# A change to a kernel

A Trainium2 kernel in Tile for eight cores. Each change is traced through the code before it is run; then its result is given, and at the end why.

## The inputs

From the reference program:

~~~python
D_MODEL = 2048
BATCH = 1
SEQ = 256
DEPTH = 1
CHUNK = 64
D_MIX = D_MODEL
HEAD_DIM = 128
LRU_HEADS = 6
D_LRU = LRU_HEADS * HEAD_DIM
CONV_A = 4
LRU_C = 8.0
CONV_GROUPS = 4
D_CONV = CONV_GROUPS * HEAD_DIM
CONV_B = 3
SB_HEADS = 6
D_SB = SB_HEADS * HEAD_DIM
Q_BLOCK = 128
IN_SPLIT_SIZES = (D_LRU, D_LRU, D_CONV, D_CONV, D_CONV, D_SB, D_SB, D_SB)
D_IN = 2 * D_LRU + 3 * D_CONV + 3 * D_SB
N_GROUPS = 4
EXPERTS_PER_GROUP = 8
N_EXPERTS = N_GROUPS * EXPERTS_PER_GROUP
TOP_K = 2
D_EXPERT = 512
ROW_BLOCK = 128
EPS = 1e-6
kernel_name = 'hymba_style_rglru_shortconv_stickbreak_hiermoe'
_drawn_inputs = setup_float32
def setup_float32(seed: int = 0) -> dict:
    key = jax.random.key(0)
    ks = jax.random.split(key, 24)
    f32 = jnp.float32
    nrm = lambda k, shape, sc: jax.random.normal(k, shape, f32) * sc
    u = jax.random.uniform(ks[9], (DEPTH, D_LRU), f32, minval=0.9, maxval=0.999)
    sig = u ** (1.0 / LRU_C)
    lam = jnp.log(sig) - jnp.log1p(-sig)
    return {
        'x': jax.random.normal(ks[0], (BATCH, SEQ, D_MODEL), f32),
        'norm_mix': 1.0 + nrm(ks[1], (DEPTH, D_MODEL), 0.1),
        'w_in': nrm(ks[2], (DEPTH, D_MODEL, D_IN), D_MODEL ** -0.5),
        'conv_a_w': nrm(ks[3], (DEPTH, CONV_A, D_LRU), CONV_A ** -0.5),
        'conv_a_b': nrm(ks[4], (DEPTH, D_LRU), 0.02),
        'lru_wa': nrm(ks[5], (DEPTH, LRU_HEADS, HEAD_DIM, HEAD_DIM), HEAD_DIM ** -0.5),
        'lru_ba': nrm(ks[6], (DEPTH, D_LRU), 0.02),
        'lru_wx': nrm(ks[7], (DEPTH, LRU_HEADS, HEAD_DIM, HEAD_DIM), HEAD_DIM ** -0.5),
        'lru_bx': nrm(ks[8], (DEPTH, D_LRU), 0.02),
        'lru_lam': lam,
        'conv_b_w': nrm(ks[10], (DEPTH, CONV_B, D_CONV), CONV_B ** -0.5),
        'q_norm': 1.0 + nrm(ks[11], (DEPTH, HEAD_DIM), 0.1),
        'k_norm': 1.0 + nrm(ks[12], (DEPTH, HEAD_DIM), 0.1),
        'mix_norm': 1.0 + nrm(ks[13], (DEPTH, D_MIX), 0.1),
        'w_out': nrm(ks[14], (DEPTH, D_MIX, D_MODEL), D_MIX ** -0.5),
        'norm_ffn': 1.0 + nrm(ks[15], (DEPTH, D_MODEL), 0.1),
        'w_router_group': nrm(ks[16], (DEPTH, D_MODEL, N_GROUPS), D_MODEL ** -0.5),
        'b_router_group': nrm(ks[17], (DEPTH, N_GROUPS), 0.01),
        'w_router_expert': nrm(ks[18], (DEPTH, D_MODEL, N_EXPERTS), D_MODEL ** -0.5),
        'b_router_expert': nrm(ks[19], (DEPTH, N_EXPERTS), 0.01),
        'w_gate': nrm(ks[20], (DEPTH, N_EXPERTS, D_MODEL, D_EXPERT), D_MODEL ** -0.5),
        'w_up': nrm(ks[21], (DEPTH, N_EXPERTS, D_MODEL, D_EXPERT), D_MODEL ** -0.5),
        'w_down': nrm(ks[22], (DEPTH, N_EXPERTS, D_EXPERT, D_MODEL), D_EXPERT ** -0.5),
    }
def setup_float32(seed=0):
    import zlib
    import numpy as np
    out = dict(_drawn_inputs(seed))
    spreads = {}
    factors = {'lru_ba': 8.0, 'lru_bx': 8.0, 'b_router_group': 8.0, 'b_router_expert': 4.225}
    for name, (base, spread) in spreads.items():
        noise = np.random.default_rng([zlib.crc32(name.encode()), seed]).standard_normal(out[name].shape)
        drawn = base * np.exp(spread * noise) if base else spread * noise
        out[name] = __import__('jax').numpy.asarray(drawn.astype(out[name].dtype))
    for name, factor in factors.items():
        out[name] = (out[name] * factor).astype(out[name].dtype)
    return out
def setup_inputs():
    return {k: jnp.asarray(v).astype(jnp.bfloat16) for k, v in setup_float32(0).items()}
~~~

## The kernel

This version passes the check below.

~~~python
import numpy as np
import concourse.bass as bass
from concourse import mybir
BF = mybir.dt.bfloat16
F32 = mybir.dt.float32
F16 = mybir.dt.float16
ACT = mybir.ActivationFunctionType
OP = mybir.AluOpType
AX = mybir.AxisListType
EN = mybir.EngineType
GROUP = [list(range(8))]
D, T, C, CP = 2048, 256, 48, 64
EPS = 1e-6
NEG = -30000.0
def input_shard_spec():
    eight = ("core_a", "core_b", "hbm")
    return {
        "w_gate": (None, eight, None, None),
        "w_up": (None, eight, None, None),
        "w_down": (None, eight, None, None),
        "w_out": (None, None, eight),
        "w_router_group": (None, eight, None),
        "w_router_expert": (None, eight, None),
    }
def kernel(tc, ins, outs):
    nc = tc.nc
    out = outs[0]
    V, S, P, G = nc.vector, nc.scalar, nc.tensor, nc.gpsimd
    def rows(ap, n):
        return ap.rearrange("(a b) -> a b", b=n)
    with tc.sbuf_pool(name="wp", bufs=9) as wp, tc.sbuf_pool(name="cp", bufs=1) as cp, tc.psum_pool(
        name="ps", bufs=4
    ) as ps:
        mxg = tc.sbuf_pool(name="mx", bufs=1)
        mx = tp = mxg.__enter__()
        def wslot(name):
            return wp.tile([128, 8192], BF, name=name, tag="w")
        def psa(shape, dt=F32, name="pa"):
            return ps.tile(shape, dt, name=name, tag="a")
        def psb(shape, dt=F32, name="pb"):
            return ps.tile(shape, dt, name=name, tag="b")
        order = tc.manual_schedule(engines={EN.PE, EN.Activation, EN.DVE, EN.Pool})
        order.__enter__()
        def within(v, hi):
            return nc.s_assert_within(v, 0, hi, skip_runtime_bounds_check_because="the core index is in range(8)")
        role, pids = {}, {}
        for eng, key in ((V, EN.DVE), (P, EN.PE), (G, EN.Pool), (S, EN.Activation)):
            pids[key] = eng.snap(eng.partition_id())
            role[key] = eng.snap(within(2 - pids[key] // 3, 2))
        tc.switch_hint(role, 3, "role")
        idb = cp.tile([128, 128], BF, name="idb")
        idh = cp.tile([128, 128], F16, name="idh")
        idf = cp.tile([128, 128], F32, name="idf")
        xh = wslot("xh")
        xt = xh[:, 0:4096].rearrange("p (t d) -> p t d", t=2)
        hT = xh[:, 4096:8192].bitcast(F16).rearrange("p (k t) -> p k t", k=16)
        for tt in range(2):
            for h in range(2):
                nc.sync.dma_start(out=xt[:, tt, h * 1024 : (h + 1) * 1024], in_=ins["x"][0, tt * 128 : (tt + 1) * 128, h * 1024 : (h + 1) * 1024])
        nm = cp.tile([16, 128], BF, name="nm")
        prm = cp.tile([26, 128], BF, name="prm")
        apid, gpid = pids[EN.Activation], pids[EN.Pool]
        spid = nc.sync.partition_id()
        sa, sb, so_ = spid // 3, spid // 6, (spid % 3) * 256
        offs = [
            so_ - sa * 3072 + sb * 4608 + 3072,
            so_ - sa * 3072 + sb * 4352 + 3840,
            so_ - sa * 1024 + 4608,
        ]
        offs = [within(o, 5376 - 256) for o in offs]
        winA, winB = wslot("winA"), wslot("winB")
        wv = [
            (winA if j < 2 else winB)[:, (j % 2) * 4096 : (j % 2 + 1) * 4096].rearrange("p (k c) -> p k c", k=16)
            for j in range(3)
        ]
        def win(j, h, eng, offs):
            eng.dma_start(
                out=wv[j][:, h * 8 : h * 8 + 8, :],
                in_=ins["w_in"][0, h * 1024 : h * 1024 + 1024, bass.ds(offs[j], 256)].rearrange("(k p) c -> p k c", p=128),
            )
        lw = mx.tile([128, 2, 2, 128], BF, name="lw")
        for j in range(2):
            win(j, 0, nc.sync, offs)
            win(j, 1, nc.sync, offs)
        wrb = mx.tile([128, 2, 36], BF, name="wrb")
        nc.sync.dma_start(out=wrb[:, :, 0:4], in_=ins["w_router_group"][0].rearrange("(p k) f -> p k f", p=128))
        nc.sync.dma_start(out=wrb[:, :, 4:36], in_=ins["w_router_expert"][0].rearrange("(p k) f -> p k f", p=128))
        nfo = mx.tile([128, 2], BF, name="nfo")
        nc.sync.dma_start(out=nfo[:], in_=ins["norm_ffn"][0, bass.ds(spid * 256, 256)].rearrange("(p k) -> p k", p=128))
        brw = cp.tile([1, 36], BF, name="brw")
        nc.sync.dma_start(out=brw[:, 0:4], in_=ins["b_router_group"][0:1, :])
        nc.sync.dma_start(out=brw[:, 4:36], in_=ins["b_router_expert"][0:1, :])
        prf = cp.tile([16, 128], BF, name="prf")
        nc.sync.dma_start(out=prf[:], in_=rows(ins["norm_ffn"][0, :], 128))
        wo = winB[:, 4096:8192].rearrange("p (c f) -> p c f", c=16)
        yg = mx.tile([128, 8, 512], F16, name="yg")
        w_out = ins["w_out"][0].rearrange("(c p) f -> p c f", p=128)
        for h in range(4):
            nc.sync.dma_start(out=wo[:, h * 4 : h * 4 + 4, :], in_=w_out[:, h * 4 : h * 4 + 4, :])
        stream = []
        def paced(o, i):
            ins_ = nc.sync.dma_start(out=o, in_=i)
            stream.append(ins_)
            if len(stream) > 4:
                tc.add_manual_dep(
                    ins_.ins,
                    stream[-5].ins.name,
                    mybir.DependencyInfo(mybir.DependencyClass.Sync, mybir.DependencyReason.DATA),
                    reason="pace",
                )
        gw, uw, dw = [], [], []
        for e in range(4):
            for lst, n in ((gw, "w_gate"), (uw, "w_up")):
                w = wslot(f"{n}{e}")
                wr = w[:].rearrange("p (k f) -> p k f", k=16)
                src = ins[n][0, e].rearrange("(k p) f -> p k f", p=128)
                for c in range(8):
                    paced(wr[:, c * 2 : c * 2 + 2, :], src[:, c * 2 : c * 2 + 2, :])
                lst.append(wr)
        for n in range(4):
            w = wslot(f"w_down{n}")
            wr = w[:].rearrange("p (e k f) -> p e k f", e=4, k=4)
            nh = 2 if n == 3 else 1
            for h in range(nh):
                w_ = 512 // nh
                for e in range(4):
                    src = ins["w_down"][0, e, :, n * 512 + h * w_ : n * 512 + (h + 1) * w_].rearrange("(k p) f -> p k f", p=128)
                    for c in range(2 // nh):
                        k0, k1 = c * 2 * nh, (c + 1) * 2 * nh
                        paced(wr[:, e, k0:k1, h * w_ : (h + 1) * w_], src[:, k0:k1, :])
            dw.append(wr)
        onesb = cp.tile([128, 128], BF, name="onesb")
        nones = cp.tile([128, 128], BF, name="nones")
        epsT = cp.tile([128, 1], F32, name="epsT")
        tiny = cp.tile([128, 1], F32, name="tiny")
        tri = cp.tile([128, 128], BF, name="tri")
        negU = cp.tile([128, 128], BF, name="negU")
        nmT = cp.tile([128, 16], F32, name="nmT")
        ss = cp.tile([128, 2, 2], F32, name="ss")
        rst = cp.tile([128, 2], F32, name="rst")
        xres = mx.tile([128, 2, 256], BF, name="xres")
        xs = yg[:].rearrange("p a b -> p (a b)").rearrange("p (t d) -> p t d", t=2)
        def begin():
            nc.scalar.dma_start(out=nm[:], in_=rows(ins["norm_mix"][0, :], 128))
            S.preload_act_table_set("natural_log_exp_and_others")
            ao_ = (apid % 3) * 256
            nc.scalar.dma_start(out=prm[0:8, :], in_=ins["conv_a_w"][0, :, bass.ds(ao_, 256)].rearrange("k (h c) -> k h c", h=2))
            nc.scalar.dma_start(out=prm[8:10, :], in_=rows(ins["conv_a_b"][0, bass.ds(ao_, 256)], 128))
            G.memset(idh[:], 0.0)
            G.affine_select(out=idh[:], in_=idh[:], pattern=[[-1, 128]], compare_op=OP.not_equal, fill=1.0, base=0, channel_multiplier=1)
            ga_, gb_, go_ = gpid // 3, gpid // 6, (gpid % 3) * 256
            for i, n in enumerate(["lru_lam", "lru_ba", "lru_bx"]):
                nc.gpsimd.dma_start(out=prm[10 + 2 * i : 12 + 2 * i, :], in_=rows(ins[n][0, bass.ds(go_, 256)], 128))
            nc.gpsimd.dma_start(out=prm[16:22, :], in_=ins["conv_b_w"][0, :, bass.ds((gpid // 7) * 256, 256)].rearrange("k (h c) -> k h c", h=2))
            nc.gpsimd.dma_start(out=prm[22:23, :], in_=ins["q_norm"][0:1, :])
            nc.gpsimd.dma_start(out=prm[23:24, :], in_=ins["k_norm"][0:1, :])
            nc.gpsimd.dma_start(out=prm[24:26, :], in_=rows(ins["mix_norm"][0, bass.ds(within(go_ - ga_ * 1280 + gb_ * 2048 + 1280, 2048 - 256), 256)], 128))
            V.memset(onesb[:], 1.0)
            V.memset(nones[:], -1.0)
            V.memset(epsT[:], EPS)
            V.memset(tiny[:], 1e-19)
            V.tensor_copy(idb[:], idh[:])
            V.tensor_copy(idf[:], idh[:])
            G.affine_select(out=tri[:], in_=onesb[:], pattern=[[1, 128]], compare_op=OP.is_gt, fill=0.0, base=0, channel_multiplier=-1)
            G.affine_select(out=negU[:], in_=nones[:], pattern=[[-1, 128]], compare_op=OP.is_ge, fill=0.0, base=0, channel_multiplier=1)
            npT = psa([128, 16], BF, name="nmT_ps")
            P.transpose(npT[:], nm[:], idb[0:16, 0:16])
            V.tensor_copy(nmT[:], npT[:])
            for tt in range(2):
                for h in range(2):
                    S.activation(out=xs[:, tt, h * 1024 : (h + 1) * 1024], in_=xt[:, tt, h * 1024 : (h + 1) * 1024], func=ACT.Square, accum_out=ss[:, tt, h : h + 1])
                V.tensor_tensor(out=ss[:, tt, 0:1], in0=ss[:, tt, 0:1], in1=ss[:, tt, 1:2], op=OP.add)
                S.activation(out=rst[:, tt : tt + 1], in_=ss[:, tt, 0:1], func=ACT.Ln, scale=1.0 / D, bias=epsT[:])
                S.activation(out=rst[:, tt : tt + 1], in_=rst[:, tt : tt + 1], func=ACT.Exp, scale=-0.5)
                V.tensor_scalar(out=xs[:, tt, :], in0=xt[:, tt, :], scalar1=rst[:, tt : tt + 1], scalar2=None, op0=OP.mult)
            for q in range(8):
                tt, kq = q // 4, q % 4
                pt = (psa if q % 2 else psb)([128, 4, 128], F16, name="xT_ps")
                for kk in range(4):
                    P.transpose(pt[:, kk, :], xs[:, tt, (kq * 4 + kk) * 128 : (kq * 4 + kk + 1) * 128], idh[:])
                if q % 4 in (0, 1):
                    V.tensor_tensor(out=hT[:, kq * 4 : kq * 4 + 4, tt * 128 : (tt + 1) * 128], in0=pt[:], in1=nmT[:, kq * 4 : kq * 4 + 4].unsqueeze(2).to_broadcast([128, 4, 128]), op=OP.mult)
                else:
                    for kk in range(4):
                        S.activation(out=hT[:, kq * 4 + kk, tt * 128 : (tt + 1) * 128], in_=pt[:, kk, :], func=ACT.Copy, scale=nmT[:, kq * 4 + kk : kq * 4 + kk + 1])
        yn = mx.tile([128, 2 * T], F16, name="yn")
        def proj_ch(j, h):
            p_ = psb([128, T], name="proj_ps")
            for k in range(16):
                P.matmul(p_[:], lhsT=wv[j][:, k, h * 128 : (h + 1) * 128], rhs=hT[:, k, :], start=(k == 0), stop=(k == 15))
            return p_
        def proj_tok(p_, j, half):
            for tt in range(2):
                for k in range(half * 8, half * 8 + 8):
                    P.matmul(p_[:, tt, :], lhsT=hT[:, k, tt * 128 : (tt + 1) * 128], rhs=wv[j][:, k, :], start=(half == 0 and tt == 0 and k == 0), stop=(half == 1 and tt == 1 and k == 15), skip_group_check=True)
        def ptrans(pool):
            pT = psa([128, 26], BF, name="prmT_ps")
            P.transpose(pT[:], prm[:], idb[0:26, 0:26])
            pr_ = pool.tile([128, 26], F32, name="pr")
            V.tensor_copy(pr_[:], pT[:])
            return pr_
        def ynorm(pool, pr_, src, lny=None):
            ysq = pool.tile([128, 2, T], BF, name="ysq")
            lny = lny or pool.tile([128, 2, T], F32, name="lny")
            yss = [psa([128, T], name="yss_ps") for _ in range(2)]
            for s in range(2):
                S.activation(out=ysq[:, s, :], in_=src[s], func=ACT.Square)
                P.matmul(yss[s][:], lhsT=onesb[:], rhs=ysq[:, s, :], start=True, stop=True)
            for s in range(2):
                S.activation(out=lny[:, s, :], in_=yss[s][:], func=ACT.Ln, scale=1.0 / 128, bias=epsT[:])
                S.activation(out=lny[:, s, :], in_=lny[:, s, :], func=ACT.Exp, scale=-0.5)
                V.scalar_tensor_tensor(out=yn[:, s * T : (s + 1) * T], in0=src[s], scalar=pr_[:, 24 + s : 25 + s], in1=lny[:, s, :], op0=OP.mult, op1=OP.mult)
        begin()
        for arm in tc.Switch(role, 3, "role"):
            with tc.sbuf_pool(name=f"arm{arm}", bufs=1) as ap_:
                def t_(name, dt=F32, shape=(128, 2, T)):
                    return ap_.tile(list(shape), dt, name=name)
                if arm != 1:
                    po = within((gpid % 3) * 256 - (gpid // 3) * 1024 + 4608, 5376 - 256)
                    for h in range(2):
                        win(2, h, nc.gpsimd, {2: po})
                else:
                    hs = gpid % 3
                    for i, n in enumerate(["lru_wa", "lru_wx"]):
                        nc.gpsimd.dma_start(out=lw[:, i, :, :], in_=ins[n][0, bass.ds(within(hs * 2, 4), 2), :, :].rearrange("a i j -> i a j"))
                if arm == 2:
                    q_ps, k_ps, v_ps = (psb([128, 2, T], name="proj_ps") for _ in range(3))
                    ngm = t_("ngm", BF, (128, 128))
                    V.tensor_scalar(out=ngm[:], in0=tri[:], scalar1=-1.0, scalar2=-NEG, op0=OP.add, op1=OP.mult)
                    proj_tok(q_ps, 0, 0)
                    proj_tok(q_ps, 0, 1)
                    for tt in range(2):
                        for k in range(16):
                            P.matmul(k_ps[:, tt, :], lhsT=hT[:, k, tt * 128 : (tt + 1) * 128], rhs=wv[1][:, k, :], start=(tt == 0 and k == 0), stop=(tt == 1 and k == 15), skip_group_check=True)
                    def norm(nme, src, t0, t1):
                        n = t1 - t0
                        v4 = src[:, t0:t1, :].rearrange("p t (h c) -> p (t h) c", h=2)
                        sq = t_(f"{nme}sq{t0}", F32, (128, 2 * n, 128))
                        nr = t_(f"{nme}nr{t0}", F32, (128, n, 2))
                        nf = nr[:].rearrange("p t h -> p (t h)")
                        S.activation(out=sq[:], in_=v4, func=ACT.Square)
                        V.tensor_reduce(out=nf, in_=sq[:], axis=AX.X, op=OP.add)
                        S.activation(out=nr[:], in_=nr[:], func=ACT.Ln, scale=1.0 / 128, bias=epsT[:])
                        S.activation(out=nr[:], in_=nr[:], func=ACT.Exp, scale=-0.5)
                        sc = t_(f"{nme}sc{t0}", F16, (128, 2 * n, 128))
                        if n == 2:
                            V.tensor_tensor(out=sc[:], in0=v4, in1=nf.unsqueeze(2).to_broadcast([128, 4, 128]), op=OP.mult)
                        else:
                            V.tensor_scalar(out=sc[:, 0, :], in0=v4[:, 0, :], scalar1=nf[:, 0:1], scalar2=None, op0=OP.mult)
                            S.activation(out=sc[:, 1, :], in_=v4[:, 1, :], func=ACT.Copy, scale=nf[:, 1:2])
                        return sc
                    def flip(dst, sc, t0):
                        for t in range(sc.shape[1] // 2):
                            for h in range(2):
                                P.transpose(dst[:, h, (t0 + t) * 128 : (t0 + t + 1) * 128], sc[:, t * 2 + h, :], idh[:])
                    qn, kn = t_("qT", F16), t_("kT", F16)
                    qs = norm("q", q_ps, 0, 2)
                    k0 = norm("k", k_ps, 0, 1)
                    pr = ptrans(ap_)
                    gqk = t_("gqk", F32, (128, 1))
                    V.scalar_tensor_tensor(out=gqk[:], in0=pr[:, 22:23], scalar=float(128.0**-0.5), in1=pr[:, 23:24], op0=OP.mult, op1=OP.mult)
                    tq, tk = psa([128, 2, T], F16, name="qT_ps"), psa([128, 2, T], F16, name="kT_ps")
                    flip(tq, qs, 0)
                    V.tensor_scalar(out=qn[:], in0=tq[:], scalar1=gqk[:], scalar2=None, op0=OP.mult)
                    flip(tk, k0, 0)
                    k1 = norm("k", k_ps, 1, 2)
                    proj_tok(v_ps, 2, 0)
                    flip(tk, k1, 1)
                    S.activation(out=kn[:, 0, :], in_=tk[:, 0, :], func=ACT.Copy)
                    V.tensor_copy(kn[:, 1, :], tk[:, 1, :])
                    mm = lambda o, l, r, st=False, sp=False: P.matmul(o, lhsT=l, rhs=r, start=st, stop=sp, skip_group_check=True)
                    Zs, az, L, W = [], [], [], []
                    for h in range(2):
                        Z = psa([128, 384], name="Z_ps")
                        mm(Z[:, 0:128], idb[:], ngm[:], st=True)
                        mm(Z[:, 256:384], idb[:], ngm[:])
                        mm(Z[:, 0:256], kn[:, h, 0:128], qn[:, h, :])
                        mm(Z[:, 256:384], kn[:, h, 128:256], qn[:, h, 128:256])
                        Zs.append(Z)
                        az.append(t_(f"az{h}", F32, (128, 384)))
                        L.append(t_(f"L{h}", F16, (128, 384)))
                        W.append(t_(f"W{h}", F16, (128, 384)))
                    S.activation(out=az[0][:], in_=Zs[0][:], func=ACT.Abs)
                    S.activation(out=az[1][:], in_=Zs[1][:], func=ACT.Abs)
                    proj_tok(v_ps, 2, 1)
                    for h in range(2):
                        S.activation(out=az[h][:], in_=az[h][:], func=ACT.Exp, scale=-1.0)
                        S.activation(out=az[h][:], in_=az[h][:], func=ACT.Ln, bias=1.0)
                        V.scalar_tensor_tensor(out=L[h][:], in0=Zs[h][:], scalar=0.0, in1=az[h][:], op0=OP.max, op1=OP.add)
                    vt = t_("vt", F16)
                    V.tensor_copy(vt[:], v_ps[:])
                    for h in range(2):
                        Z = Zs[h]
                        mm(Z[:, 0:256], negU[:], L[h][:, 0:256])
                        mm(Z[:, 128:256], nones[:], L[h][:, 256:384])
                        mm(Z[:, 256:384], negU[:], L[h][:, 256:384], sp=True)
                        S.activation(out=W[h][:], in_=Z[:], func=ACT.Exp)
                    ysrc = []
                    for h in range(2):
                        yc = psb([128, T], name="yc_ps")
                        mm(yc[:], vt[:, 0, h * 128 : (h + 1) * 128], W[h][:, 0:256], st=True)
                        mm(yc[:, 128:256], vt[:, 1, h * 128 : (h + 1) * 128], W[h][:, 256:384], sp=True)
                        ysrc.append(yc[:])
                    ynorm(ap_, pr, ysrc)
                elif arm == 1:
                    xpad = t_("xpad", F16, (128, 2, 4 + T))
                    V.memset(xpad[:, :, 0:4], 0.0)
                    xa_ps = [proj_ch(0, h) for h in range(2)]
                    pr = ptrans(ap_)
                    col = lambda i: pr[:, i : i + 1]
                    spl, spn, sp8 = t_("spl", F32, (128, 2)), t_("spn", F32, (128, 2)), t_("sp8", F32, (128, 2, 2))
                    lam = pr[:, 10:12]
                    S.activation(out=spl[:], in_=lam, func=ACT.Abs)
                    S.activation(out=spl[:], in_=spl[:], func=ACT.Exp, scale=-1.0)
                    S.activation(out=spl[:], in_=spl[:], func=ACT.Ln, bias=1.0)
                    S.preload_act_table_set("sigmoid_and_others")
                    dg = t_("dg", BF, (128, 4, 2, 128))
                    for k in range(4):
                        for h in range(2):
                            V.tensor_scalar(out=dg[:, k, h, :], in0=idb[:], scalar1=col(2 * k + h), scalar2=None, op0=OP.mult)
                    V.tensor_scalar(out=spn[:], in0=lam, scalar1=-1.0, scalar2=0.0, op0=OP.mult, op1=OP.max)
                    V.tensor_tensor(out=spl[:], in0=spl[:], in1=spn[:], op=OP.add)
                    V.tensor_scalar(out=sp8[:, 0, :], in0=spl[:], scalar1=8.0, scalar2=None, op0=OP.mult)
                    V.tensor_scalar(out=sp8[:, 1, :], in0=spl[:], scalar1=-8.0, scalar2=None, op0=OP.mult)
                    ga_ps = [proj_ch(1, 0)]
                    for h in range(2):
                        V.tensor_copy(xpad[:, h, 4:], xa_ps[h][:])
                    xac, xab = t_("xac"), t_("xab", F16)
                    g2, tg = t_("g2"), t_("tg")
                    r_, i_, th = t_("r_"), t_("i_"), t_("th")
                    cps = []
                    for h in range(2):
                        cps.append(psa([128, T], name="conv_ps"))
                        for k in range(4):
                            P.matmul(cps[h][:], lhsT=dg[:, k, h, :], rhs=xpad[:, h, 1 + k : 1 + k + T], start=(k == 0), stop=(k == 3))
                        S.activation(out=xab[:, h, :], in_=cps[h][:], func=ACT.Identity, bias=col(8 + h))
                    gps = []
                    for h in range(2):
                        gp = psa([128, 2, T], name="gate_ps")
                        for i in range(2):
                            P.matmul(gp[:, i, :], lhsT=lw[:, i, h, :], rhs=xab[:, h, :], start=True, stop=True)
                        gps.append(gp)
                        S.activation(out=r_[:, h, :], in_=gp[:, 0, :], func=ACT.Sigmoid, bias=col(12 + h))
                        S.activation(out=th[:, h, :], in_=r_[:, h, :], func=ACT.Tanh, scale=sp8[:, 0, h : h + 1])
                    ga_ps.append(proj_ch(1, 1))
                    for h in range(2):
                        V.tensor_scalar(out=xac[:, h, :], in0=cps[h][:], scalar1=col(8 + h), scalar2=None, op0=OP.add)
                        S.activation(out=i_[:, h, :], in_=gps[h][:, 1, :], func=ACT.Sigmoid, bias=col(14 + h))
                    for h in range(2):
                        S.activation(out=g2[:, h, :], in_=ga_ps[h][:], func=ACT.Square)
                        V.scalar_tensor_tensor(out=g2[:, h, :], in0=g2[:, h, :], scalar=1.0 / 0.044715, in1=ga_ps[h][:], op0=OP.add, op1=OP.mult)
                    for h in range(2):
                        S.activation(out=tg[:, h, :], in_=g2[:, h, :], func=ACT.Tanh, scale=0.7978845608028654 * 0.044715)
                    S.preload_act_table_set("natural_log_exp_and_others")
                    a_, l1, l2, hh = r_, t_("l1"), th, g2
                    for h in range(2):
                        G.tensor_tensor(out=i_[:, h, :], in0=i_[:, h, :], in1=xac[:, h, :], op=OP.mult)
                        V.scalar_tensor_tensor(out=tg[:, h, :], in0=tg[:, h, :], scalar=1.0, in1=ga_ps[h][:], op0=OP.add, op1=OP.mult)
                    for h in range(2):
                        S.activation(out=l1[:, h, :], in_=th[:, h, :], func=ACT.Ln, scale=2.0, bias=tiny[:])
                        S.activation(out=l2[:, h, :], in_=th[:, h, :], func=ACT.Ln, bias=1.0)
                        V.tensor_tensor(out=l1[:, h, :], in0=l1[:, h, :], in1=l2[:, h, :], op=OP.subtract)
                    for h in range(2):
                        S.activation(out=a_[:, h, :], in_=r_[:, h, :], func=ACT.Exp, scale=sp8[:, 1, h : h + 1])
                        S.activation(out=l1[:, h, :], in_=l1[:, h, :], func=ACT.Exp, scale=0.5)
                        V.tensor_tensor(out=l1[:, h, :], in0=l1[:, h, :], in1=i_[:, h, :], op=OP.mult)
                        V.tensor_tensor_scan(out=hh[:, h, :], data0=a_[:, h, :], data1=l1[:, h, :], initial=0.0, op0=OP.mult, op1=OP.add)
                        V.scalar_tensor_tensor(out=hh[:, h, :], in0=tg[:, h, :], scalar=0.5, in1=hh[:, h, :], op0=OP.mult, op1=OP.mult)
                    ynorm(ap_, pr, [hh[:, 0, :], hh[:, 1, :]], l1)
                else:
                    cg, cpad, ca = t_("cg"), t_("cpad", F32, (128, 2, 2 + T)), t_("ca")
                    V.memset(cpad[:, :, 0:2], 0.0)
                    b_ps = [proj_ch(0, h) for h in range(2)]
                    pr = ptrans(ap_)
                    c_ps = [psa([128, T], name="proj_c") for h in range(2)]
                    for h in range(2):
                        for k in range(16):
                            P.matmul(c_ps[h][:], lhsT=wv[1][:, k, h * 128 : (h + 1) * 128], rhs=hT[:, k, :], start=(k == 0), stop=(k == 15))
                        S.activation(out=cg[:, h, :], in_=c_ps[h][:], func=ACT.Copy)
                    x_ps = [proj_ch(2, h) for h in range(2)]
                    for s in range(2):
                        V.tensor_tensor(out=cpad[:, s, 2:], in0=x_ps[s][:], in1=cg[:, s, :], op=OP.mult)
                        S.activation(out=ca[:, s, :], in_=cpad[:, s, 0:T], func=ACT.Copy, scale=pr[:, 16 + s : 17 + s])
                        for k in range(1, 3):
                            V.scalar_tensor_tensor(out=ca[:, s, :], in0=cpad[:, s, k : k + T], scalar=pr[:, 16 + 2 * k + s : 17 + 2 * k + s], in1=ca[:, s, :], op0=OP.mult, op1=OP.add)
                        V.tensor_tensor(out=ca[:, s, :], in0=ca[:, s, :], in1=b_ps[s][:], op=OP.mult)
                    ynorm(ap_, pr, [ca[:, 0, :], ca[:, 1, :]], cg)
        def exchange(o, i, **pat):
            with tc.collective(replica_groups=GROUP, shared_outs=[o], sems=1) as cc:
                (rv,) = cc.sems
                inc = cc.remote_dma_broadcast_einops(o, i, remote_sem=rv, **pat)
                cc.wait_inc(rv, inc, acquire=[o])
        vpid = nc.vector.partition_id()
        id8 = cp.tile([128, 128], BF, name="id8")
        V.tensor_scalar(out=id8[:], in0=idf[:], scalar1=0.125, scalar2=None, op0=OP.mult)
        sel = cp.tile([128, 16], BF, name="sel")
        with nc.allow_low_precision(reason="0/1 values"):
            V.tensor_reduce(out=sel[:], in_=idf[:].rearrange("p (r a) -> p a r", a=16), axis=AX.X, op=OP.add)
        iot = cp.tile([128, C], F32, name="iot")
        G.iota(iot[:], pattern=[[1, C]], base=0, channel_multiplier=0, allow_small_or_imprecise_dtypes=True)
        Sw = cp.tile([128, 2, 4, CP], BF, name="Sw")
        G.memset(Sw[:], 0.0)
        vpid = pids[EN.DVE]
        V.tensor_copy(xres[:], xt[:, :, bass.ds(vpid * 256, 256)])
        wr = mx.tile([128, 2, 36], F32, name="wr")
        V.tensor_tensor(out=wr[:], in0=wrb[:], in1=nfo[:].unsqueeze(2).to_broadcast([128, 2, 36]), op=OP.mult)
        hid = []
        for e in range(4):
            h = cp.tile([128, 4, CP], BF, name=f"hid{e}")
            G.memset(h[:], 0.0)
            hid.append(h)
        exchange(yg[:], yn[:], repeat="R p f -> S p R f")
        x2f = mx.tile([128, 2, 256], F32, name="x2f")
        x2m = cp.tile([128, 2, 256], BF, name="x2m")
        lgm = cp.tile([128, 2, 37], F32, name="lgm")
        xT2p = psa([128, 4, 128], name="x2T_ps")
        j2 = mx.tile([128, T], F32, name="j2")
        for tt in range(2):
            px = psb([128, 256], name="x2_ps")
            for c in range(16):
                r, s = c // 2, c % 2
                ct = 10 + c if r < 3 else 2 * (r - 3) + s
                P.matmul(px[:], lhsT=yg[:, r, s * T + tt * 128 : s * T + (tt + 1) * 128], rhs=wo[:, ct, :], start=(c == 0), stop=(c == 15))
            V.tensor_tensor(out=x2f[:, tt, :], in0=px[:], in1=xres[:, tt, :], op=OP.add)
            S.activation(out=x2m[:, tt, :], in_=x2f[:, tt, :], func=ACT.Copy)
        for tt in range(2):
            for kk in range(2):
                P.transpose(xT2p[:, tt * 2 + kk, :], x2f[:, tt, :].rearrange("p (c k) -> p k c", k=2)[:, kk, :], idf[:])
            S.activation(out=j2[:], in_=x2f[:, tt, :], func=ACT.Square, accum_out=lgm[:, tt, 36:37])
        x2T = mx.tile([128, 4, 128], F32, name="x2T")
        V.tensor_copy(x2T[:], xT2p[:])
        lp = psa([128, 2, 36], name="lg_ps")
        for tt in range(2):
            for kk in range(2):
                P.matmul(lp[:, tt, :], lhsT=x2T[:, tt * 2 + kk, :], rhs=wr[:, kk, :], start=(kk == 0), stop=(kk == 1))
        V.tensor_copy(lgm[:, :, 0:36], lp[:])
        npF = psa([128, 16], BF, name="nfT_ps")
        P.transpose(npF[:], prf[:], idb[0:16, 0:16])
        nfT = cp.tile([128, 16], F32, name="nfT")
        V.tensor_copy(nfT[:], npF[:])
        bps = psa([128, 36], name="br_ps")
        P.matmul(bps[:], lhsT=onesb[0:1, :], rhs=brw[:], start=True, stop=True)
        brt = cp.tile([128, 36], F32, name="brt")
        V.tensor_copy(brt[:], bps[:])
        x2g = cp.tile([128, 8, 512], BF, name="x2g")
        lgg = cp.tile([128, 8, 74], F32, name="lgg")
        with tc.collective(replica_groups=GROUP, shared_outs=[x2g[:], lgg[:]], sems=2) as cc:
            s0, s1 = cc.sems
            i0 = cc.remote_dma_broadcast_einops(x2g[:], x2m[:].rearrange("p a b -> p (a b)"), remote_sem=s0, repeat="R p f -> S p R f")
            i1 = cc.remote_dma_broadcast_einops(lgg[:], lgm[:].rearrange("p a b -> p (a b)"), remote_sem=s1, repeat="R p f -> S p R f")
            cc.wait_inc(s0, i0, acquire=[x2g[:]])
            cc.wait_inc(s1, i1, acquire=[lgg[:]])
        x2v = x2g[:].rearrange("p r (t f) -> p t r f", t=2)
        lg = cp.tile([128, 2, 37], F32, name="lg")
        V.tensor_reduce(out=lg[:].rearrange("p a b -> p (a b)"), in_=lgg[:].rearrange("p r f -> p f r"), axis=AX.X, op=OP.add)
        rs2 = cp.tile([128, 2], F32, name="rs2")
        S.activation(out=rs2[:], in_=lg[:, :, 36], func=ACT.Ln, scale=1.0 / D, bias=epsT[:])
        S.activation(out=rs2[:], in_=rs2[:], func=ACT.Exp, scale=-0.5)
        lo = cp.tile([128, 2, 36], F32, name="lo")
        for tt in range(2):
            V.scalar_tensor_tensor(out=lo[:, tt, :], in0=lg[:, tt, 0:36], scalar=rs2[:, tt : tt + 1], in1=brt[:], op0=OP.mult, op1=OP.add)
        gm = cp.tile([128, 2], F32, name="gm")
        V.tensor_reduce(out=gm[:], in_=lo[:, :, 0:4], axis=AX.X, op=OP.max)
        gs = cp.tile([128, 2, 4], F32, name="gs")
        V.tensor_tensor(out=gs[:], in0=lo[:, :, 0:4], in1=gm[:].unsqueeze(2).to_broadcast([128, 2, 4]), op=OP.subtract)
        gk = cp.tile([128, 2, 4], F32, name="gk")
        V.tensor_scalar(out=gk[:], in0=gs[:], scalar1=0.0, scalar2=-1.0, op0=OP.is_ge, op1=OP.add)
        S.activation(out=gs[:], in_=gs[:], func=ACT.Exp)
        den = cp.tile([128, 2], F32, name="den")
        V.tensor_reduce(out=den[:], in_=gs[:], axis=AX.X, op=OP.add)
        le = cp.tile([128, 2, 32], F32, name="le")
        for tt in range(2):
            V.scalar_tensor_tensor(
                out=le[:, tt, :].rearrange("p (g e) -> p g e", g=4),
                in0=gk[:, tt, :].unsqueeze(2).to_broadcast([128, 4, 8]),
                scalar=1e30,
                in1=lo[:, tt, 4:36].rearrange("p (g e) -> p g e", g=4),
                op0=OP.mult,
                op1=OP.add,
            )
        m8 = cp.tile([128, 2, 8], F32, name="m8")
        for tt in range(2):
            V.max(out=m8[:, tt, :], in_=le[:, tt, :])
        st = cp.tile([128, 2, 32], F32, name="st")
        V.tensor_tensor(out=st[:], in0=le[:], in1=m8[:, :, 1:2].to_broadcast([128, 2, 32]), op=OP.is_ge)
        V.tensor_tensor(out=le[:], in0=le[:], in1=m8[:, :, 0:1].to_broadcast([128, 2, 32]), op=OP.subtract)
        S.activation(out=le[:], in_=le[:], func=ACT.Exp)
        V.tensor_tensor(out=le[:], in0=le[:], in1=st[:], op=OP.mult)
        e2 = cp.tile([128, 2], F32, name="e2")
        V.tensor_reduce(out=e2[:], in_=le[:], axis=AX.X, op=OP.add)
        V.tensor_tensor(out=e2[:], in0=e2[:], in1=den[:], op=OP.mult)
        V.reciprocal(e2[:], e2[:])
        so = cp.tile([128, 2, 4], F32, name="so")
        V.tensor_copy(so[:], st[:, :, bass.ds(vpid * 4, 4)])
        sob = cp.tile([128, 2, 4], BF, name="sob")
        V.tensor_copy(sob[:], so[:])
        go = cp.tile([128, 2, 4], F32, name="go")
        V.tensor_tensor(out=go[:], in0=le[:, :, bass.ds(vpid * 4, 4)], in1=e2[:].unsqueeze(2).to_broadcast([128, 2, 4]), op=OP.mult)
        pp = psa([128, 2, 4], name="pos_ps")
        P.matmul(pp[:, 0, :], lhsT=tri[:], rhs=sob[:, 0, :], start=True, stop=True)
        P.matmul(pp[:, 1, :], lhsT=tri[:], rhs=sob[:, 1, :], start=True, stop=False)
        P.matmul(pp[:, 1, :], lhsT=onesb[:], rhs=sob[:, 0, :], start=False, stop=True)
        pos = cp.tile([128, 2, 4], F32, name="pos")
        V.scalar_tensor_tensor(out=pos[:], in0=so[:], scalar=-1000.0, in1=pp[:], op0=OP.mult, op1=OP.add)
        V.tensor_scalar(out=pos[:], in0=pos[:], scalar1=1000.0, scalar2=None, op0=OP.add)
        Dg = cp.tile([128, 2, 4, C], BF, name="Dg")
        Sg = cp.tile([128, 2, 4 * C], BF, name="Sg")
        V.tensor_tensor(out=Dg[:].rearrange("p t e c -> p (t e) c"), in0=iot[:].unsqueeze(1).to_broadcast([128, 8, C]), in1=pos[:].rearrange("p t e -> p (t e)").unsqueeze(2).to_broadcast([128, 8, C]), op=OP.subtract)
        for tt in range(2):
            V.tensor_scalar(out=Sg[:, tt, :], in0=Dg[:, tt, :, :].rearrange("p e c -> p (e c)"), scalar1=0.0, scalar2=rs2[:, tt : tt + 1], op0=OP.is_equal, op1=OP.mult)
        mxg.__exit__(None, None, None)
        lateg = tc.sbuf_pool(name="late", bufs=2, reuse_waits="tile")
        lp_ = tp = lateg.__enter__()
        xe = lp_.tile([128, 16, 4 * C], BF, name="xe", bufs=1)
        for k2 in range(8):
            gx = (psa if k2 % 2 else psb)([128, 2, 4 * C], name="gx_ps")
            for kk in range(2):
                k = k2 * 2 + kk
                for tt in range(2):
                    P.matmul(
                        gx[:, kk, :],
                        lhsT=x2g[:, k // 2, tt * 256 + (k % 2) * 128 : tt * 256 + (k % 2) * 128 + 128],
                        rhs=Sg[:, tt, :],
                        start=(tt == 0),
                        stop=(tt == 1),
                    )
            if k2 % 2:
                V.tensor_tensor(out=xe[:, k2 * 2 : k2 * 2 + 2, :], in0=gx[:], in1=nfT[:, k2 * 2 : k2 * 2 + 2].unsqueeze(2).to_broadcast([128, 2, 4 * C]), op=OP.mult)
            else:
                for kk in range(2):
                    S.activation(out=xe[:, k2 * 2 + kk, :], in_=gx[:, kk, :], func=ACT.Copy, scale=nfT[:, k2 * 2 + kk : k2 * 2 + kk + 1])
        S.preload_act_table_set("silu_and_others")
        for e in range(4):
            h = hid[e]
            gu = psb([128, 8, C], name="gu_ps")
            for half, wt in ((0, gw[e]), (1, uw[e])):
                for k in range(16):
                    for m in range(4):
                        P.matmul(
                            gu[:, half * 4 + m, :],
                            lhsT=wt[:, k, m * 128 : (m + 1) * 128],
                            rhs=xe[:, k, e * C : (e + 1) * C],
                            start=(half == 0 and k == 0 and m == 0),
                            stop=(half == 1 and k == 15),
                            skip_group_check=True,
                        )
            sg = tp.tile([128, 4, C], F32, name="sg", tag="sg")
            S.activation(out=sg[:], in_=gu[:, 0:4, :], func=ACT.Silu)
            V.tensor_tensor(out=h[:, :, 0:C], in0=sg[:], in1=gu[:, 4:8, :], op=OP.mult)
            if e == 1:
                V.scalar_tensor_tensor(out=Sw[:, :, :, 0:C], in0=Dg[:], scalar=0.0, in1=go[:].unsqueeze(3).to_broadcast([128, 2, 4, C]), op0=OP.is_equal, op1=OP.mult)
            if e == 2:
                pw = psa([128, 4, 128], BF, name="pw_ps")
                for pair in range(2):
                    for tt in range(2):
                        P.transpose(pw[:, pair * 2 + tt, :], Sw[:, tt, pair * 2 : pair * 2 + 2, :].rearrange("p e c -> p (e c)"), idb[:])
                Pw = cp.tile([128, 4, 128], BF, name="Pw")
                V.tensor_copy(Pw[:], pw[:])
        chunks = [(0, 0, 512), (1, 0, 512), (2, 0, 512), (3, 0, 256), (3, 256, 256)]
        last = len(chunks) - 1
        def produce(i):
            n, c0, w = chunks[i]
            yr = tp.tile([128, 2, w], BF, name="yr", tag="yr")
            for pair in range(2):
                od = psb([128, w], name="od_ps")
                for hk in range(4):
                    for j in range(2):
                        e = pair * 2 + j
                        P.matmul(od[64 * j : 64 * j + 64, :], lhsT=hid[e][:, hk, :], rhs=dw[n][:, e, hk, c0 : c0 + w], start=(hk == 0), stop=(hk == 3))
                if pair == 0:
                    V.tensor_copy(yr[:, pair, :], od[:])
                else:
                    S.copy(yr[:, pair, :], od[:])
            part = tp.tile([128, 2, w], BF, name="part", tag="part")
            for tt in range(2):
                pc = psa([128, w], name="pc_ps")
                r0 = n * 2 + c0 // 256
                P.matmul(pc[:], lhsT=id8[:], rhs=x2v[:, tt, r0 : r0 + w // 256, :], start=True, stop=False)
                for pair in range(2):
                    P.matmul(pc[:], lhsT=Pw[:, pair * 2 + tt, :], rhs=yr[:, pair, :], start=False, stop=(pair == 1))
                if tt == 0:
                    V.tensor_copy(part[:, tt, :], pc[:])
                else:
                    S.copy(part[:, tt, :], pc[:])
            return part
        def total(i, rcv):
            w = chunks[i][2]
            fin = tp.tile([16, 2, w], BF, name="fin", tag="fin")
            for tt in range(2):
                pf = psa([16, w], name="pf_ps")
                P.matmul(pf[:], lhsT=sel[:], rhs=rcv[:, tt, :], start=True, stop=True)
                if tt == 0:
                    V.tensor_copy(fin[:, tt, :], pf[:])
                else:
                    S.copy(fin[:, tt, :], pf[:])
            return fin
        rcvs = [lp_.tile([128, 2, w], BF, name=f"rcv{i}", bufs=1) for i, (_, _, w) in enumerate(chunks)]
        obs = [lp_.tile([128, 2, w], BF, name=f"ob{i}", bufs=1) for i, (_, _, w) in enumerate(chunks)]
        with tc.collective(replica_groups=GROUP, shared_outs=[t[:] for t in rcvs + obs], sems=2 * len(chunks)) as cc:
            sems = cc.sems
            def scatter(i, part):
                return cc.remote_dma_broadcast_einops(rcvs[i][:], part[:], remote_sem=sems[2 * i], rearrange="R (S a) t f -> S (R a) t f")
            def gather(i):
                fin = total(i, rcvs[i])
                return cc.remote_dma_broadcast_einops(obs[i][:], fin[:], remote_sem=sems[2 * i + 1], repeat="R a t f -> S (R a) t f")
            def store(i, inc):
                cc.wait_inc(sems[2 * i + 1], inc, acquire=[obs[i][:]])
                n, c0, w = chunks[i]
                nc.sync.dma_start(out=out[0, :, n * 512 + c0 : n * 512 + c0 + w].rearrange("(t p) f -> p t f", p=128), in_=obs[i][:])
            si, gi = {}, {}
            for i in range(last + 1):
                part = produce(i)
                si[i] = scatter(i, part)
                if i > 0:
                    cc.wait_inc(sems[2 * i - 2], si[i - 1], acquire=[rcvs[i - 1][:]])
                    gi[i - 1] = gather(i - 1)
                if i > 1:
                    store(i - 2, gi[i - 2])
            cc.wait_inc(sems[2 * last], si[last], acquire=[rcvs[last][:]])
            gi[last] = gather(last)
            store(last - 1, gi[last - 1])
            store(last, gi[last])
        lateg.__exit__(None, None, None)
        order.__exit__(None, None, None)
~~~

## The check

Each version is built for the chip and then run in the instruction-level simulator with its race detector on. The run must end, and the outputs must be finite and agree with the reference within bounds. A version can fail by a data race, a semaphore race, a deadlock, NaN or inf, wrong values, a read of memory that it has not written, or a refusal by the build. The simulator fills memory that was never written with NaN and refuses most reads of bytes that still belong to an earlier tile. Tile gives a tile its slot at its first write; tiles of one tag take their slots in the order in which the code first writes them, while other ready work may be reordered; a deadlock over slots is found when the kernel is built. The race detector takes semaphore waits and drains, with what follows from them, as order. Queue order serves between TensorE's matmuls and transposes, except in the row-tile case below; on another engine it does not order a compute instruction's write after an earlier compute instruction's read, whatever the distance. It also counts as data races, when nothing orders them, two engines on one PSUM bank and 32-partition quadrant, reads included; two matmuls from different row tiles of one tiling mode into one bank and quadrant; and two Pool instructions in which different Q7 cores both read or both write the same 16 partitions, the cores being counted from each operand's start partition. A wait on an engine's compute instruction covers its earlier compute instructions. Most reads of SBUF or PSUM bytes last written under another tensor's name are refused, padding included.

## Change 1, to the kernel above

~~~diff
--- before.py
+++ after.py
@@ -1,6 +1,8 @@
 import numpy as np
 import concourse.bass as bass
 from concourse import mybir
+from concourse.libnrt import PhysicalAddress
+from concourse.replica_groups import get_dma_mask_from_physical, logical_to_physical_core_id
 BF = mybir.dt.bfloat16
 F32 = mybir.dt.float32
 F16 = mybir.dt.float16
@@ -602,9 +604,22 @@
                 return cc.remote_dma_broadcast_einops(rcvs[i][:], part[:], remote_sem=sems[2 * i], rearrange="R (S a) t f -> S (R a) t f")
             def gather(i):
                 fin = total(i, rcvs[i])
-                return cc.remote_dma_broadcast_einops(obs[i][:], fin[:], remote_sem=sems[2 * i + 1], repeat="R a t f -> S (R a) t f")
+                for arm in tc.SwitchCoreId([EN.Pool], n=128):
+                    r = arm.logical % 8
+                    to = PhysicalAddress.from_phys(logical_to_physical_core_id(arm.logical - r))
+                    mask = get_dma_mask_from_physical(arm.pa.phys, to.phys)
+                    cc.remote_dma(
+                        obs[i][r * 16 : r * 16 + 16],
+                        fin[:],
+                        remote_sem=sems[2 * i + 1],
+                        pid=to.pnc,
+                        routing_id=to.rid,
+                        dma_engine_mask=mask,
+                    )
+                    if r == 0:
+                        inc = sum(get_dma_mask_from_physical(logical_to_physical_core_id(arm.logical + p), to.phys).bit_count() for p in range(8))
+                        cc.wait_inc(sems[2 * i + 1], inc, acquire=[obs[i][:]])
             def store(i, inc):
-                cc.wait_inc(sems[2 * i + 1], inc, acquire=[obs[i][:]])
                 n, c0, w = chunks[i]
                 nc.sync.dma_start(out=out[0, :, n * 512 + c0 : n * 512 + c0 + w].rearrange("(t p) f -> p t f", p=128), in_=obs[i][:])
             si, gi = {}, {}
~~~

### Trace

1. The diff, hunk by hunk.
 - Hunk 1 adds imports: `PhysicalAddress`, `get_dma_mask_from_physical`, `logical_to_physical_core_id`. No memory is touched.
 - Hunk 2, in `gather`: the broadcast of `fin` into `obs[i]` of every core becomes a `tc.SwitchCoreId([EN.Pool], n=128)`, with one `cc.remote_dma` per arm into `obs[i][r * 16 : r * 16 + 16]` of core `arm.logical - r`, on `sems[2 * i + 1]`. For `r == 0` alone, a sum `inc` and a `cc.wait_inc(..., acquire=[obs[i][:]])` follow. The `return` is gone.
 - Hunk 2, in `store`: the `wait_inc` with `acquire=[obs[i][:]]` is removed. The store DMA stays.

2. Names and return values. `gi[i - 1] = gather(i - 1)` now stores None, and `store(i - 2, gi[i - 2])` passes it as `inc`, which `store` no longer reads. The name `arm` is reused from an earlier loop that is over. No Python error follows.

3. Shapes of the new transfer. `fin` is `[16, 2, w]`; `obs[i]` is `[128, 2, w]`. With r = 0 the slice is rows 0 to 15, with r = 3 rows 48 to 63, with r = 7 rows 112 to 127. Each is `[16, 2, w]`, BF on both sides, SBUF to SBUF, and the eight are disjoint and cover 128 rows. The old pattern `"R a t f -> S (R a) t f"` gave sender R the same rows. The layout on the receiving core is unchanged.

4. Which core receives? `to` comes from `arm.logical - r`. For logical 0 to 7, r = 0 to 7 and the target is always 0; for logical 8 to 15 it is 8. Within one group of eight, exactly one core gets data; in this run that is core 0. Previously the `S` axis made every core a receiver.

5. Semaphore count on core 0. Sender p uses a mask from its own physical id to `to.phys`; the receiver sums `.bit_count()` of the masks for p = 0 to 7 with the same `to.phys`. Does the sum match what arrives? It uses the same function and the same pairs, so if each engine in the mask adds one, the total is exact. The Trainium skill on DMA says each participating engine posts a +1 after its data, which fits a count of mask bits. How `remote_dma` counts is left to the builder. For i = 0 to 4 the indices are 1, 3, 5, 7, 9 of ten; scatter uses 0, 2, 4, 6, 8. Within this collective no semaphore serves twice, so no other transfer of it can satisfy this wait.

6. Can core 0 hang on Pool? Middle trip i = 2: `produce(2)`, `scatter(2)`, wait for scatter 1, then `gather(1)`, with core 0 waiting inside the arm. The other seven reach their own `gather(1)` after all eight scatter 1 transfers, and core 0 issued scatter 1 at i = 1, before this wait. None of the seven waits for core 0 to get past its gather 1 wait before sending its own gather 1 part. Last trip: `si[4]` waits for scatters already issued, then `gather(4)`. No circle forms. The wait for chunk i moves earlier than its old place in `store`, which costs time only.

7. Source lifetime: `fin` has tag `fin` with two slots, and five tiles pass through. The transfer reads `fin` and a third `fin` takes the first slot. Is there a tracked reader? The remote DMA is issued through `cc` with `fin[:]` as input, so the release depends on that accessor. The printed code does not show how dependencies out of a core switch are joined; nothing printed contradicts it.

8. Store on core 0. `acquire=[obs[i][:]]` in its arm precedes the `nc.sync.dma_start` reading `obs[i][:]` in program order, and the data of all eight senders has landed by the satisfied wait. Core 0 stores right values.

9. Store on cores 1 to 7. `store(i, ...)` is not inside any switch, so each core runs `nc.sync.dma_start(out=out[0, :, ...], in_=obs[i][:])`. Who writes `obs[i]` there? By step 4 no sender targets them. A search of the remaining code: `obs` is created in the list, named in `shared_outs`, named in `gather`, read in `store`. No memset and no local copy exists. The removed `wait_inc` was the only acquire on those cores, and the broadcast their only writer. So seven cores read all of `obs[0]` to `obs[4]` with no write under that name.

10. What lies in those bytes? The late pool opens after `mxg.__exit__`. Late tiles before `obs`: `xe` 6144 B, `sg` two of 768, `rcvs` 8192; about 16 KB precede `obs` if placed in order. The mx tiles come to about 17 KB (`yg` alone 8192), and arm pools lay above: arm 1 holds nine or so 2 KB buffers, roughly 20 KB, so cores 3 to 5 had written about 37 KB. On that placement `obs` on those cores covers old `arm1` bytes. On cores 6 and 7 arm 0 has about 7 KB, which on that placement reaches about the end of `obs`; any address past it may never have been written and hold NaN. The exact addresses are not printed, but either case is a read of bytes not written under this name.

11. Could only core 0's output matter? The design hints at it, and the harness's choice of cores is not printed. Even so, the read happens in the run on the other cores, and the stated check refuses reads of bytes that belong to an earlier tile. Were the reads unchecked, fresh bytes would put NaN in their `out`.

12. Weighing. Core 0's path is consistent. The fault is certain on every schedule for cores 1 to 7: the unguarded store of `obs[i]`, first met at `store(0, ...)` in trip i = 2. Refusal of the read ranks above NaN in an output, since in either case the bytes were not written under this name. The forecast is a read of memory that was not written or still holds another tile's data; a pass would need the other cores' reads to go unchecked.

Verdict before the run: it reads memory that it has not written, or goes out of bounds (chance of passing: 17 in 100).

### Result

The version read memory that it had not written, or went out of bounds.

~~~text
concourse.bass_interp.WorkerFailure: Worker process crashed during simulation: 2 (exit code 1), 3 (exit code 1), 4 (exit code 1), 5 (exit code 1), 6 (exit code 1), 7 (exit code 1)
Worker 2 raised RuntimeError: Attempt to read data for sbuf tensor ob0_1697 (id: 132) accessed memory that's potentially conflicting with
- ngm_749 (line 219, id: 63)
- qT_815 (line 219, id: 64)
- x2T_1024 (line 432, id: 99)
~~~

## Trying a fix

Step 9 found this: Worker 2's refused read of `ob0_1697`, over bytes of `ngm_749`, `qT_815` and `x2T_1024`, is the unguarded store of `obs[0]`. The store is made to run only where data lands, so it moves into the `r == 0` arm, on Pool, the switched engine.

~~~diff
--- before.py
+++ after.py
@@ -620,8 +620,7 @@
                         inc = sum(get_dma_mask_from_physical(logical_to_physical_core_id(arm.logical + p), to.phys).bit_count() for p in range(8))
                         cc.wait_inc(sems[2 * i + 1], inc, acquire=[obs[i][:]])
-            def store(i, inc):
-                n, c0, w = chunks[i]
-                nc.sync.dma_start(out=out[0, :, n * 512 + c0 : n * 512 + c0 + w].rearrange("(t p) f -> p t f", p=128), in_=obs[i][:])
-            si, gi = {}, {}
+                        n, c0, w = chunks[i]
+                        nc.gpsimd.dma_start(out=out[0, :, n * 512 + c0 : n * 512 + c0 + w].rearrange("(t p) f -> p t f", p=128), in_=obs[i][:])
+            si = {}
             for i in range(last + 1):
                 part = produce(i)
@@ -629,11 +628,7 @@
                 if i > 0:
                     cc.wait_inc(sems[2 * i - 2], si[i - 1], acquire=[rcvs[i - 1][:]])
-                    gi[i - 1] = gather(i - 1)
-                if i > 1:
-                    store(i - 2, gi[i - 2])
+                    gather(i - 1)
             cc.wait_inc(sems[2 * last], si[last], acquire=[rcvs[last][:]])
-            gi[last] = gather(last)
-            store(last - 1, gi[last - 1])
-            store(last, gi[last])
+            gather(last)
         lateg.__exit__(None, None, None)
         order.__exit__(None, None, None)
~~~

Only the receiving core now reads `obs[i]`, after its own arm's announced count. Pool there may stand at that count, but the peers' parts need only scatters issued earlier, so no circle forms. Five stores cover all columns. The open risks are the sum of mask bits, never reached by the failed run, and the outputs of cores 1 to 7, which stay unwritten and would fail if they are compared. A pass is somewhat likelier than not. Chance of passing: 57 in 100.

The patched version passed the check.

The run confirms that the store now reads `obs[i]` only where parts land, and that the mask count holds in the simulator; a chip was not run. The patch cures the fault, though core 0's stores leave the sync queue for Pool. Outputs of cores 1 to 7, now unwritten, are evidently not compared. "unguarded store" is false: the padded count guarded it. "never reached by the failed run" was not shown.

## Why change 1 failed

The check's rule decides: it refuses most reads of bytes last written under another tensor's name, this store's read among them. Before the change the broadcast wrote every core's `obs[i]`. A met wait does not restore that: the join pads cores 1 to 7 up to the largest count, with no bytes delivered.

On a chip the failing version would store stale bytes there and leave core 0's result alone, so by the code only the checker objects; a chip was not run.

The trace in hindsight. Step 9 decided it, resting on step 4. The message lists workers 2 to 7; what worker 8 read before the run ended is not shown.

Step 6 is false in "core 0 waiting inside the arm" and "which costs time only": `wait_inc` as called in this kernel executes nothing and itself holds no engine, so no wait moved earlier on Pool in the failing version. In the patched version the DMA inside the arm does wait there.

Step 10's "nine or so 2 KB buffers" is eight in arm 1 (seven F32 tiles and `dg`); about 19.6 KB in all, so "roughly 20 KB" holds.

Step 12's "unguarded store" is false: the join pads the count, so on cores 1 to 7 the store does wait, but for no data.

Step 10's placement was a guess. For worker 2 the message settles it: tiles of arm 2 and `x2T` underlie `ob0`. Never-written bytes on cores 6 and 7 were not shown. Step 11's doubt is settled by the patched version, which passes with `out` unwritten on cores 1 to 7.

To carry over. When a broadcast to all cores becomes a send to only some of them, check every read of the destination that a core left out still executes: a satisfied count there, which a join may have padded, does not mean that any bytes were written.
